# A change to a kernel

A Trainium2 kernel in Tile. Each change is traced through the code before it is run; then its result is given, and at the end why.

## The inputs

From the reference program:

~~~python
D_MODEL = 1024
BATCH = 1
SEQ = 1024
DEPTH = 2
HEAD_DIM = 64
A_HEADS = 4
A_WIDTH = A_HEADS * HEAD_DIM
DILATED_PATTERNS = ((128, 1), (512, 4), (2048, 16))
ALIBI_MAX_EXP = 8.0
B_HEADS = 6
B_Q_RANK = 256
B_KV_RANK = 128
B_NOPE = 64
B_ROPE = 32
B_V = 64
B_QK = B_NOPE + B_ROPE
B_WIDTH = B_HEADS * B_V
C_HEADS = 6
C_KV_HEADS = 2
C_WIDTH = C_HEADS * HEAD_DIM
C_KV_WIDTH = C_KV_HEADS * HEAD_DIM
MIX_WIDTH = A_WIDTH + B_WIDTH + C_WIDTH
GRID_W = 64
ROPE_THETA = 10000.0
Q_BLOCK = 128
NORM_EPS = 1e-6
MASK_VALUE = -1e30
IN_SPLITS = (A_WIDTH, A_WIDTH, A_WIDTH, A_WIDTH,
             B_Q_RANK, B_KV_RANK, B_ROPE, B_WIDTH,
             C_WIDTH, C_KV_WIDTH, C_KV_WIDTH, C_WIDTH)
IN_COLS = sum(IN_SPLITS)
kernel_name = 'hybrid_dilated_mla_axial_gqa_encoder'
_drawn_inputs = setup_inputs
def setup_inputs(seed: int = 0) -> dict:
    key = jax.random.key(seed)
    ks = jax.random.split(key, 16)
    def nrm(k, shape, scale):
        return jax.random.normal(k, shape, jnp.float32) * scale
    def gain(k, shape):
        return 1.0 + 0.02 * jax.random.normal(k, shape, jnp.float32)
    return {
        'x': jax.random.normal(ks[0], (BATCH, SEQ, D_MODEL), jnp.float32),
        'norm_g': gain(ks[1], (DEPTH, D_MODEL)),
        'w_in': nrm(ks[2], (DEPTH, D_MODEL, IN_COLS), D_MODEL ** -0.5),
        'a_q_norm_g': gain(ks[3], (DEPTH, HEAD_DIM)),
        'a_k_norm_g': gain(ks[4], (DEPTH, HEAD_DIM)),
        'b_q_lat_norm_g': gain(ks[5], (DEPTH, B_Q_RANK)),
        'b_kv_lat_norm_g': gain(ks[6], (DEPTH, B_KV_RANK)),
        'w_b_q_up': nrm(ks[7], (DEPTH, B_Q_RANK, B_HEADS * B_QK), B_Q_RANK ** -0.5),
        'w_b_kv_up': nrm(ks[8], (DEPTH, B_KV_RANK, B_HEADS * (B_NOPE + B_V)), B_KV_RANK ** -0.5),
        'b_q_norm_g': gain(ks[9], (DEPTH, B_QK)),
        'b_k_norm_g': gain(ks[10], (DEPTH, B_QK)),
        'c_q_norm_g': gain(ks[11], (DEPTH, HEAD_DIM)),
        'c_k_norm_g': gain(ks[12], (DEPTH, HEAD_DIM)),
        'w_out': nrm(ks[13], (DEPTH, MIX_WIDTH, D_MODEL), MIX_WIDTH ** -0.5),
    }
def setup_inputs(seed=0):
    import zlib
    import numpy as np
    out = dict(_drawn_inputs(seed))
    spreads = {}
    factors = {'norm_g': 8.0,
     'a_q_norm_g': 8.0,
     'a_k_norm_g': 8.0,
     'b_q_lat_norm_g': 8.0,
     'b_kv_lat_norm_g': 8.0,
     'b_q_norm_g': 8.0,
     'b_k_norm_g': 8.0,
     'c_q_norm_g': 8.0,
     'c_k_norm_g': 8.0}
    for name, (base, spread) in spreads.items():
        noise = np.random.default_rng([zlib.crc32(name.encode()), seed]).standard_normal(out[name].shape)
        drawn = base * np.exp(spread * noise) if base else spread * noise
        out[name] = jnp.asarray(drawn.astype(out[name].dtype))
    for name, factor in factors.items():
        out[name] = (out[name] * factor).astype(out[name].dtype)
    return out
~~~

## The kernel

This version passes the check below. Parts that the changes do not touch are left out, as marked.

~~~python
import math
from contextlib import ExitStack
import concourse.bass as bass
import concourse.tile as tile
from concourse import mybir
from concourse._compat import with_exitstack
F32 = mybir.dt.float32
F32R = mybir.dt.float32r
I32 = mybir.dt.int32
AF = mybir.ActivationFunctionType
ALU = mybir.AluOpType
AX = mybir.AxisListType
P = 128
SEQ = 1024
NCH = SEQ // P
DEPTH = 2
EPS = 1e-6
RSQRT_SEED = 0x5F3759DF
LAT = 416
BQK = 96
AH, BH, CH = 4, 6, 6
N_U = 30
@with_exitstack
def hybrid_encoder(
    ctx: ExitStack,
# ... lines 26 to 30 left out
):
    nc = tc.nc
    V, G, A, T = nc.vector, nc.gpsimd, nc.scalar, nc.tensor
    cp = ctx.enter_context(tc.tile_pool(name="consts", bufs=1))
    sp = ctx.enter_context(tc.tile_pool(name="work", bufs=1))
    pp = ctx.enter_context(tc.tile_pool(name="psum", bufs=2, space=bass.MemoryType.PSUM))
    dp = ctx.enter_context(tc.tile_pool(name="scratch", bufs=1, space=bass.MemoryType.DRAM))
    ctx.enter_context(tc.manual_schedule())
    uid = [0]
    def nm(s):
        uid[0] += 1
        return f"{s}_{uid[0]}"
    def U(dt=F32, shape=(P, SEQ)):
        return sp.tile(list(shape), dt, tag="U", name=nm("u"), bufs=N_U)
    def QB(dt=F32, shape=(P, 1152)):
        return sp.tile(list(shape), dt, tag="QB", name=nm("qb"), bufs=8)
    def H(dt=F32, shape=(P, 512)):
        return sp.tile(list(shape), dt, tag="H", name=nm("h"), bufs=4)
    def WR(dt=F32, shape=(P, 512)):
        return sp.tile(list(shape), dt, tag="Wr", name=nm("wr"), bufs=3)
    def WH(shape=(P, 512)):
        return sp.tile(list(shape), F32R, tag="Wh", name=nm("wh"), bufs=4)
    def WL(shape=(P, 512)):
        return sp.tile(list(shape), F32R, tag="Wl", name=nm("wl"), bufs=4)
    def SM(n, tag="sm", bufs=1, dt=F32):
        return sp.tile([P, n], dt, tag=tag, name=nm(tag), bufs=bufs)
    def PS():
        return pp.tile([P, 1024], F32, tag="S", name=nm("S"), bufs=2)
    def PT():
        return pp.tile([P, 512], F32, tag="T", name=nm("T"), bufs=4)
    def PA():
        return pp.tile([P, 512], F32, tag="T", name=nm("acc"), bufs=4)
    def f32(ap):
        return ap.bitcast(F32)
    ident = cp.tile([P, P], F32, name="ident")
    nc.sync.dma_start(ident, ident_in)
    ones = cp.tile([P, P], F32, name="ones")
    V.memset(ones, 1.0)
    cosc = cp.tile([P, NCH, 64], F32, name="cosc")
    sinc = cp.tile([P, NCH, 64], F32, name="sinc")
    cosb = cp.tile([P, NCH, 32], F32, name="cosb")
    sinb = cp.tile([P, NCH, 32], F32, name="sinb")
    def load_tables():
        nc.sync.dma_start(cosb, cosb_in)
        nc.sync.dma_start(sinb, sinb_in)
        nc.sync.dma_start(cosc, cosc_in)
        nc.sync.dma_start(sinc, sinc_in)
    def rsqrt(x, n, tag):
        y = SM(n, tag + "y", 2)
        a = SM(n, tag + "a", 1)
        yi, xi = y.bitcast(I32), x.bitcast(I32)
        V.tensor_scalar(yi, xi, 1, None, ALU.logical_shift_right)
        V.tensor_scalar(yi, yi, -1, RSQRT_SEED, ALU.mult, ALU.add)
        for _ in range(3):
            V.tensor_tensor(a, y, y, ALU.mult)
            V.scalar_tensor_tensor(a, a, -0.5, x, ALU.mult, ALU.mult)
            V.scalar_tensor_tensor(y, a, 1.5, y, ALU.add, ALU.mult)
        return y
    def head_factors(ss, reps, n, r, r2, tag):
        m = NCH * reps
        t = SM(m, tag + "t", 1)
        if r is None:
            V.tensor_scalar(t, ss, 1.0 / n, EPS, ALU.mult, ALU.add)
            return rsqrt(t, m, tag)
        tv = t.rearrange("p (c h) -> p c h", h=reps)
        V.tensor_tensor(tv, ss.rearrange("p (c h) -> p c h", h=reps),
                        r2.unsqueeze(2).to_broadcast([P, NCH, reps]), ALU.mult)
        V.tensor_scalar(t, t, 1.0 / n, EPS, ALU.mult, ALU.add)
        y = rsqrt(t, m, tag)
        yv = y.rearrange("p (c h) -> p c h", h=reps)
        V.tensor_tensor(yv, yv, r.unsqueeze(2).to_broadcast([P, NCH, reps]), ALU.mult)
        return y
    flip = [0]
    def split(raw, hi, lo, eng=None):
        A.activation(hi, raw, AF.Copy)
        if eng is None:
            flip[0] ^= 1
            eng = V if flip[0] else G
        eng.tensor_tensor(lo, raw, f32(hi), ALU.subtract)
    class Stream:
        def __init__(self):
            self.todo, self.ready = [], []
        def add(self, src, shape, wide=False):
            self.todo.append((src, shape, wide))
        def fetch(self, depth):
# ... lines 116 to 130 left out
        def hold(self):
            self.todo.append(None)
        def go_on(self):
            assert self.todo.pop(0) is None
        def next(self, depth=3):
            self.fetch(1)
            piece = self.ready.pop(0)
            self.fetch(depth)
            return piece
    ws = Stream()
    def x_prepare(k, x32, g_sb, xh, xl, ss):
        hi, lo = U(F32R), U(F32R)
        A.activation(hi, x32, AF.Copy, scale=g_sb[:, k:k + 1])
        V.scalar_tensor_tensor(lo, x32, g_sb[:, k:k + 1], f32(hi), ALU.mult, ALU.subtract)
        xh.append(hi)
        xl.append(lo)
        if k == 0:
            A.activation(ss, x32, AF.Square)
        else:
            sq = QB()[:, :SEQ]
            A.activation(sq, x32, AF.Square)
            G.tensor_tensor(ss, ss, sq, ALU.add)
    def banks8():
        t0, t1, a0, a1 = PT(), PT(), PA(), PA()
        s0, s1 = PS(), PS()
        return [t0, t1, a0, a1, s0[:, :512], s0[:, 512:], s1[:, :512], s1[:, 512:]]
    def project(n, xh, xl, before=None, depth=3):
        bk = banks8()
        for k in range(8):
            if before is not None:
                before(k)
            wh, wl = ws.next(depth)
            for c in range(NCH):
                o = bk[c][:, :n]
                s = slice(c * P, (c + 1) * P)
                T.matmul(o, xh[k][:, s], wh, start=(k == 0), stop=False)
                T.matmul(o, xl[k][:, s], wh, start=False, stop=False)
                T.matmul(o, xh[k][:, s], wl, start=False, stop=(k == 7))
        return bk
    x_scr = dp.tile([SEQ, SEQ], F32, name="x_scr")
    def load_gains(l):
        g = {}
        g["x"] = sp.tile([P, 8], F32, tag="gx", name=nm("gx"), bufs=2)
        nc.sync.dma_start(g["x"], norm_g[l])
        return g
    def load_gains2(l, g):
        g["lat"] = sp.tile([P, 3], F32, tag="glat", name=nm("glat"), bufs=1)
        nc.sync.dma_start(g["lat"], lat_g[l])
        ga = sp.tile([P, 2], F32, tag="ga", name=nm("ga"), bufs=1)
        for half in range(2):
            nc.sync.dma_start(ga[64 * half:64 * half + 64, :], a_g[l].rearrange("t d -> d t"))
        gaq = sp.tile([P, 1], F32, tag="gaq", name=nm("gaq"), bufs=1)
        V.tensor_scalar(gaq, ga[:, 0:1], 0.125, None, ALU.mult)
        g["aq"], g["ak"] = gaq, ga[:, 1:2]
        gb = sp.tile([P, 2], F32, tag="gb", name=nm("gb"), bufs=1)
        V.memset(gb, 1.0)
        nc.sync.dma_start(gb[0:64, :], b_g[l, :, 0:64].rearrange("t d -> d t"))
        gbq = sp.tile([P, 1], F32, tag="gbq", name=nm("gbq"), bufs=1)
        V.tensor_scalar(gbq, gb[:, 0:1], BQK ** -0.5, None, ALU.mult)
        g["bq"], g["bk"] = gbq, gb[:, 1:2]
        gpe = sp.tile([P, 2, 32], F32, tag="gpe", name=nm("gpe"), bufs=1)
# ... lines 192 to 195 left out
        gc = sp.tile([P, 8, 64], F32, tag="gc", name=nm("gc"), bufs=1)
        V.tensor_scalar(gc[:, 0:6, :], gc2[:, 0:1, :].to_broadcast([P, 6, 64]), 0.125, None, ALU.mult)
        V.tensor_copy(gc[:, 6:8, :], gc2[:, 1:2, :].to_broadcast([P, 2, 64]))
        g["c"] = gc
    state = {}
    stores = []
    def later(f):
        stores.append(f)
    def flush(keep=2):
        while len(stores) > keep:
            stores.pop(0)()
    def layer(l, xh, xl, ss, g, bg_x):
        qa = dp.tile([SEQ, 768], F32, name=nm("qa"))
        qc = dp.tile([SEQ, 640], F32, name=nm("qc"))
        va = dp.tile([SEQ, AH, P], F32, name=nm("va"))
        vc = dp.tile([SEQ, 2, P], F32, name=nm("vc"))
        vb = dp.tile([SEQ, BH, P], F32, name=nm("vb"))
        gates = dp.tile([8, P, SEQ], F32, name=nm("gates"))
        stats2 = dp.tile([AH, 2, SEQ], F32, name=nm("stats2"))
        scale2 = dp.tile([AH, SEQ], F32, name=nm("scale2"))
        bk = project(LAT, xh, xl, bg_x)
        rawl = []
        ssq = SM(NCH, "ssq")
        sskv = SM(NCH, "sskv")
        for c in range(NCH):
            if c % 2 == 0:
                rawl.append(U(F32, (P, 2, LAT)))
            A.activation(rawl[-1][:, c % 2, :], bk[c][:, :LAT], AF.Copy)
        if l == 0:
            load_tables()
        load_gains2(l, g)
        ps = PT()
        for c in range(NCH):
            T.matmul(ps[:, c:c + 1], ss[:, c * P:(c + 1) * P], ones[:, 0:1], start=True, stop=True)
# ... lines 230 to 245 left out
        kpe = sp.tile([P, NCH, 32], F32, tag="kpe", name=nm("kpe"), bufs=1)
# ... lines 247 to 260 left out
        def v_evac(c):
            vt = QB(F32R)[:, :768].rearrange("p (h e) -> p h e", e=P)
            src = bkv[c][:, :384].rearrange("p (h d) -> p h d", d=64)
            A.activation(vt[:, :, 0:64], src, AF.Copy, scale=r[:, c:c + 1])
            V.scalar_tensor_tensor(vt[:, :, 64:128], src, r[:, c:c + 1], f32(vt[:, :, 0:64]), ALU.mult, ALU.subtract)
            later(lambda: nc.sync.dma_start(va[c * P:(c + 1) * P], f32(vt[:, 0:4, :])))
            later(lambda: nc.sync.dma_start(vc[c * P:(c + 1) * P], f32(vt[:, 4:6, :])))
# ... lines 268 to 287 left out
        for half in range(2):
# ... lines 289 to 307 left out
        for c in range(NCH):
            s = slice(c * P, (c + 1) * P)
            pk, pv = PT(), PA()
            for o, w in ((pk[:, :384], slice(0, 384)), (pv[:, :384], slice(384, 768))):
                T.matmul(o, lat_h[2][:, s], kvh[:, w], start=True, stop=False)
                T.matmul(o, lat_l[2][:, s], kvh[:, w], start=False, stop=False)
                T.matmul(o, lat_h[2][:, s], kvl[:, w], start=False, stop=True)
            kv3 = kraw[c // 2][:, c % 2, :].rearrange("p (h d) -> p h d", d=BQK)
            A.activation(kv3[:, :, 0:64], pk[:, :384].rearrange("p (h d) -> p h d", d=64), AF.Copy)
            V.tensor_copy(kv3[:, :, 64:96], kpe[:, c:c + 1, :].to_broadcast([P, BH, 32]))
            pv3 = pv[:, :384].rearrange("p (h d) -> p h d", d=64)
            vt = U(F32R)[:, :768].rearrange("p (h e) -> p h e", e=P)
            A.activation(vt[:, :, 0:64], pv3, AF.Copy)
            V.tensor_tensor(vt[:, :, 64:128], pv3, f32(vt[:, :, 0:64]), ALU.subtract)
            later(lambda c=c, vt=vt: nc.sync.dma_start(vb[c * P:(c + 1) * P], f32(vt)))
        tasks = []
        credit = [0.0]
        def run(us):
            credit[0] += us
            while tasks and credit[0] >= tasks[0][0]:
                flush()
                cost, f = tasks.pop(0)
                credit[0] -= cost
                f()
        def task(cost, f):
            tasks.append((cost, f))
        ssb = SM(2 * NCH * BH, "ssb")
        ssb4 = ssb.rearrange("p (t c h) -> p t c h", t=2, h=BH)
        bf = {}
        def b_stat(t, c):
            raw = (qraw, kraw)[t][c // 2][:, c % 2, :]
            sq = U()[:, :576]
            A.activation(sq, raw, AF.Square)
            V.tensor_reduce(ssb4[:, t, c, :], sq.rearrange("p (h d) -> p h d", d=BQK), op=ALU.add, axis=AX.X)
        def b_factor():
            t = SM(2 * NCH * BH, "bt")
            V.tensor_scalar(t, ssb, 1.0 / BQK, EPS, ALU.mult, ALU.add)
            bf["f"] = rsqrt(t, 2 * NCH * BH, "fb").rearrange("p (t c h) -> p t c h", t=2, h=BH)
        def b_norm(t, j):
            raw = (qraw, kraw)[t][j]
            v = raw.rearrange("p c (h d) -> p (c h) d", d=BQK)
            f = bf["f"][:, t, 2 * j:2 * j + 2, :].rearrange("p c h -> p (c h)")
            (G if t else V).tensor_tensor(v, v, f.unsqueeze(2).to_broadcast([P, 2 * BH, BQK]), ALU.mult)
        def b_rope(t, j):
            raw = (qraw, kraw)[t][j]
# ... lines 353 to 367 left out
        for t in (0, 1):
            for c in range(NCH):
                task(0.8, lambda t=t, c=c: b_stat(t, c))
        task(2.7, b_factor)
        for t in (0, 1):
            for j in range(4):
                task(1.3, lambda t=t, j=j: b_norm(t, j))
        for t in (0, 1):
            for j in range(4):
                task(2.5, lambda t=t, j=j: b_rope(t, j))
        def evac_raw(bk):
            tiles = []
            for c in range(NCH):
                if c % 2 == 0:
                    tiles.append(U(F32, (P, 2, 512)))
                A.activation(tiles[-1][:, c % 2, :], bk[c], AF.Copy)
            return tiles
        def hd_stat(raw, dst, j):
            sq = U()
            A.activation(sq, raw[j].rearrange("p c n -> p (c n)"), AF.Square)
            V.tensor_reduce(dst[:, 16 * j:16 * j + 16], sq.rearrange("p (h d) -> p h d", d=64), op=ALU.add, axis=AX.X)
        craw = evac_raw(project(512, xh, xl, lambda k: run(3.0)))
        ssc = SM(64, "ssa")
        cf = {}
        def c_factor():
            cf["f"] = head_factors(ssc, 8, 64, r, r2, "fa")
        def c_norm(j):
            v = craw[j].rearrange("p c (h d) -> p (c h) d", d=64)
            V.tensor_tensor(v, v, cf["f"][:, 16 * j:16 * j + 16].unsqueeze(2).to_broadcast([P, 16, 64]), ALU.mult)
            G.tensor_tensor(craw[j], craw[j],
                            g["c"].rearrange("p h d -> p (h d)").unsqueeze(1).to_broadcast([P, 2, 512]), ALU.mult)
        def c_rope(j):
            t1, t2 = U(), U()
            v = craw[j].rearrange("p c (h d) -> p c h d", d=64)
            V.tensor_tensor(t1.rearrange("p (c h d) -> p c h d", c=2, d=64), v,
                            cosc[:, 2 * j:2 * j + 2, :].unsqueeze(2).to_broadcast([P, 2, 8, 64]), ALU.mult)
            for cc in range(2):
                src = craw[j][:, cc, :].rearrange("p (h b f i) -> p h b f i", b=2, f=2, i=16)
                dst = t2[:, 512 * cc:512 * cc + 512].rearrange("p (h b f i) -> p h b f i", b=2, f=2, i=16)
                sn = sinc[:, 2 * j + cc, :].rearrange("p (b f i) -> p b f i", f=2, i=16)
                for hf in range(2):
                    V.tensor_tensor(dst[:, :, :, hf, :], src[:, :, :, 1 - hf, :],
                                    sn[:, :, hf, :].unsqueeze(1).to_broadcast([P, 8, 2, 16]), ALU.mult)
            for cc in range(2):
                o = U()
                b = 512 * cc
                V.tensor_tensor(o[:, 0:384], t1[:, b:b + 384], t2[:, b:b + 384], ALU.add)
                dup = [q[:, b + 384:b + 512].rearrange("p (h d) -> p h d", d=64).unsqueeze(2).to_broadcast([P, 2, 2, 64])
                       for q in (t1, t2)]
                V.tensor_tensor(o[:, 384:640].rearrange("p (h t d) -> p h t d", t=2, d=64), dup[0], dup[1], ALU.add)
                c = 2 * j + cc
                later(lambda c=c, o=o: nc.sync.dma_start(qc[c * P:(c + 1) * P, :], o[:, :640]))
        for j in range(4):
            task(1.2, lambda j=j: hd_stat(craw, ssc, j))
        task(2.7, c_factor)
        for j in range(4):
            task(1.2, lambda j=j: c_norm(j))
            task(4.2, lambda j=j: c_rope(j))
        r_bc = U()
        ps = PS()
        for c in range(NCH):
            d = H()[:, :P]
            V.tensor_scalar(d, ident, r[:, c:c + 1], None, ALU.mult)
            T.matmul(ps[:, c * P:(c + 1) * P], ones, d, start=True, stop=True)
        A.activation(r_bc, ps, AF.Copy)
        def gate(m, hook=None):
            ps = [PT(), PT()]
            for k in range(8):
                if k % 4 == 0:
                    wh, wl = ws.next(3)
                w = slice((k % 4) * P, (k % 4) * P + P)
                for half in range(2):
                    s = slice(half * 512, half * 512 + 512)
                    T.matmul(ps[half], wh[:, w], xh[k][:, s], start=(k == 0), stop=False)
                    T.matmul(ps[half], wh[:, w], xl[k][:, s], start=False, stop=False)
                    T.matmul(ps[half], wl[:, w], xh[k][:, s], start=False, stop=(k == 7))
                run(0.8)
                if hook is not None:
                    hook(m, k)
            for half in range(2):
                s = slice(half * 512, half * 512 + 512)
                u = H()
                V.tensor_tensor(u, ps[half], r_bc[:, s], ALU.mult)
                A.activation(u, u, AF.Silu)
                later(lambda m=m, s=s, u=u: nc.sync.dma_start(gates[m, :, s], u))
        for m in range(4):
            gate(m)
        araw = evac_raw(project(512, xh, xl, lambda k: run(3.0)))
        ssa = SM(64, "ssa")
        af = {}
        def a_factor():
            af["f"] = head_factors(ssa, 8, 64, r, r2, "fa")
        def a_norm(c):
            o = U()
            src = araw[c // 2][:, c % 2, :].rearrange("p (h d) -> p h d", d=64)
            f = af["f"][:, 8 * c:8 * c + 8]
            V.tensor_tensor(o[:, 0:256].rearrange("p (h d) -> p h d", d=64), src[:, 0:4, :],
                            f[:, 0:4].unsqueeze(2).to_broadcast([P, 4, 64]), ALU.mult)
            V.tensor_tensor(o[:, 256:768].rearrange("p (h t d) -> p h t d", t=2, d=64),
                            src[:, 4:8, :].unsqueeze(2).to_broadcast([P, 4, 2, 64]),
                            f[:, 4:8].unsqueeze(2).unsqueeze(3).to_broadcast([P, 4, 2, 64]), ALU.mult)
            later(lambda c=c, o=o: nc.sync.dma_start(qa[c * P:(c + 1) * P, :], o[:, :768]))
        for j in range(4):
            task(1.2, lambda j=j: hd_stat(araw, ssa, j))
        task(2.7, a_factor)
        for c in range(NCH):
            task(1.0, lambda c=c: a_norm(c))
        yh, yl = [None] * 8, [None] * 8
        pairs = {}
        heads = [("b", h) for h in range(BH)] + [("c", h) for h in range(CH)]
        QT, KT, VT, TAB = {}, {}, {}, {}
        def b_prep(h, t, half):
            hd = ("b", h)
            if t == 0 and half == 0:
                QT[hd] = [U(F32R), U(F32R)]
            if t == 1 and half == 0:
                KT[hd] = [U(F32R), U(F32R)]
            hi, lo = (QT, KT)[t][hd]
            ps = PT()
            for i in range(4):
                c = 4 * half + i
                T.transpose(ps[0:BQK, i * P:(i + 1) * P],
                            (qraw, kraw)[t][c // 2][:, c % 2, h * BQK:(h + 1) * BQK], ident)
            s = slice(half * 512, half * 512 + 512)
            gg = g["bk" if t else "bq"][0:BQK]
            A.activation(hi[0:BQK, s], ps[0:BQK], AF.Copy, scale=gg)
            V.scalar_tensor_tensor(lo[0:BQK, s], ps[0:BQK], gg, f32(hi[0:BQK, s]), ALU.mult, ALU.subtract)
        def load_tok(src, col, half):
            t = WR(F32, (P, 4, P))
            nc.sync.dma_start(t, src[half * 512:(half + 1) * 512, col:col + P].rearrange("(c p) d -> p c d", p=P))
            return t
        def transpose4(tok):
            ps = PT()
            for i in range(4):
                T.transpose(ps[:, i * P:(i + 1) * P], tok[:, i, :], ident)
            return ps
        def scaled_split(hi, lo, ps, rows, gg):
            if gg is None:
                A.activation(hi, ps[rows], AF.Copy)
                V.tensor_tensor(lo, ps[rows], f32(hi), ALU.subtract)
            else:
                A.activation(hi, ps[rows], AF.Copy, scale=gg[rows])
                V.scalar_tensor_tensor(lo, ps[rows], gg[rows], f32(hi), ALU.mult, ALU.subtract)
        LO, HI = slice(0, 64), slice(64, 128)
        toks = {}
        def q_load(kind, src, pair, half):
            toks[kind, "q", pair, half] = load_tok(src, pair * P, half)
        def q_prep(kind, pair, half, gg):
            if half == 0:
                for i in range(2):
                    QT[kind, 2 * pair + i] = U(F32R)
            ps = transpose4(toks.pop((kind, "q", pair, half)))
            toks[kind, "qt", pair, half] = ps
            q_prep2(kind, pair, half, gg, 0)
        def q_prep2(kind, pair, half, gg, i):
            s = slice(half * 512, half * 512 + 512)
            q = QT[kind, 2 * pair + i]
            ps = toks[kind, "qt", pair, half]
            hi, lo = (HI, LO) if i else (LO, HI)
            scaled_split(q[hi, s], q[lo, s], ps, hi, gg)
        def k_load(kind, src, col, kv, half):
            toks[kind, "k", kv, half] = load_tok(src, col + kv * P, half)
        def k_prep(kind, kv, half, gg):
            if half == 0:
                KT[kind, kv] = [(QB(F32R)[:, :SEQ] if kind == "a" else U(F32R)) for _ in range(2)]
            ps = transpose4(toks.pop((kind, "k", kv, half)))
            s = slice(half * 512, half * 512 + 512)
            hi, lo = KT[kind, kv]
            scaled_split(hi[:, s], lo[:, s], ps, slice(0, P), gg)
        def v_load(src, hd):
            kind, h = hd
            t = (QB if kind == "c" else U)(F32R)[:, :SEQ].rearrange("p (c e) -> p c e", e=P)
            VT[hd] = t
            nc.sync.dma_start(f32(t), src[:, h, :].rearrange("(c p) e -> p c e", p=P))
        def v_block(hd, j):
            kind, h = hd
            return VT[hd if kind == "b" else ("c", h // 3)][:, j, :]
        Pt, Sx = {}, {}
        def qk(hd, c):
            kind, h = hd
            s = slice(c * P, (c + 1) * P)
            ps = PS()
            if kind == "b":
                (qh, ql), (kh, kl) = QT[hd], KT[hd]
                terms = [(qh[0:BQK], kh[0:BQK]), (ql[0:BQK], kh[0:BQK]), (qh[0:BQK], kl[0:BQK])]
            else:
                kh, kl = KT["c", h // 3]
                terms = [(QT[hd], kh), (QT[hd], kl)]
# ... lines 556 to 562 left out
        def soft(hd, c):
            ps, nmax = Sx.pop((hd, c))
            p = U()
            den = SM(1, "den", 6)
            A.activation(p, ps, AF.Exp, bias=nmax, accum_out=den)
            Pt[hd, c] = (p, den)
        def norm(hd, c):
            p, den = Pt[hd, c]
            rec = SM(1, "rec", 6)
            V.reciprocal(rec, den)
            G.tensor_scalar(p, p, rec, 1.0, ALU.mult, ALU.mult)
        accs, PTs = {}, {}
        def split_pt(ps):
            ph, pl = WH(), WL()
            A.activation(ph, ps, AF.Copy)
            V.tensor_tensor(pl, ps, f32(ph), ALU.subtract)
            return ph, pl
        def tv_t(hd, half, j):
            ps = PT()
            for i in range(4):
                T.transpose(ps[:, i * P:(i + 1) * P], Pt[hd, 4 * half + i][0][:, j * P:(j + 1) * P], ident)
            PTs[hd, half, j] = split_pt(ps)
            if j == 7:
                for i in range(4):
                    Pt.pop((hd, 4 * half + i))
        def tv_v(hd, half, j):
            if j == 0:
                accs[hd, half] = PA()
            acc = accs[hd, half]
            ph, pl = PTs.pop((hd, half, j))
            w = v_block(hd, j)
            T.matmul(acc, w, ph, start=(j == 0), stop=False)
            T.matmul(acc, w, pl, start=False, stop=(j == 7))
        def feat(hd):
            kind, h = hd
            n = h + {"a": 0, "b": AH, "c": AH + BH}[kind]
            return n // 2, n % 2
        def gate_load(fc):
            gt = U()
            nc.sync.dma_start(gt, gates[fc])
            pairs[fc] = [U(), gt]
        def fin_gate(fc, half):
            y, gt = pairs[fc]
            w = slice(half * 512, half * 512 + 512)
            G.tensor_tensor(y[:, w], y[:, w], gt[:, w], ALU.mult)
        def fin_split(fc, half):
            y, _ = pairs[fc]
            w = slice(half * 512, half * 512 + 512)
            if half == 0:
                yh[fc], yl[fc] = U(F32R), U(F32R)
            else:
                pairs.pop(fc)
            A.activation(yh[fc][:, w], y[:, w], AF.Copy)
            G.tensor_tensor(yl[fc][:, w], y[:, w], f32(yh[fc][:, w]), ALU.subtract)
        def tv_end(hd, half):
            acc = accs.pop((hd, half))
            fc, par = feat(hd)
            if fc not in pairs:
                gate_load(fc)
            rows = slice(64 * par, 64 * par + 64)
            y = pairs[fc][0]
            t0, t1 = H(), H()
            A.activation(t0[rows], acc[LO], AF.Copy)
            A.activation(t1[rows], acc[HI], AF.Copy)
            G.tensor_tensor(y[rows, half * 512:half * 512 + 512], t0[rows], t1[rows], ALU.add)
        Vs, Vcl, Sa, Pa, Xa, Xe = {}, {}, {}, {}, {}, {}
        def a_load_v(h):
            vs = QB(F32R)[:, :1152].rearrange("p (b e) -> p b e", e=P)
            nc.sync.dma_start(f32(vs[0:64, 0, :]), va[0:64, h, :])
            nc.sync.dma_start(f32(vs[:, 1:8, :]), va[64:960, h, :].rearrange("(b p) e -> p b e", p=P))
            nc.sync.dma_start(f32(vs[0:64, 8, :]), va[960:1024, h, :])
            vcl = QB(F32R)[:, :SEQ].rearrange("p (r s e) -> p r s e", r=4, s=2)
            for rr in range(4):
                nc.sync.dma_start(f32(vcl[:, rr]), va[:, h, :].rearrange("(s p r) e -> r p s e", p=P, r=4)[rr])
            Vs[h], Vcl[h] = vs, vcl.rearrange("p r s e -> p (r s) e")
        def a_load_tab(h):
            tab = sp.tile([P, 768], F32, tag="tab", name=nm("tab"), bufs=2)
            nc.sync.dma_start(tab, bias_in[h])
            TAB[h] = tab
        def a_win(n):
            k0 = 128 * n - 64
            return k0, (64 if n == 0 else 0), (192 if n == 7 else 256)
        def a_s(h, m):
            if m == 0:
                Xa[h] = sp.tile([P, 2, 24], F32, tag="st", name=nm("st"), bufs=3)
# ... lines 648 to 673 left out
        def a_exp(h, n):
            _, a, b = a_win(n)
            pt = Pa[h, n // 2][:, n % 2, :]
            nmx, den = Xa[h][:, 0], Xa[h][:, 1]
            A.activation(pt[:, a:b], pt[:, a:b], AF.Exp, bias=nmx[:, n:n + 1], scale=-1.0,
                         accum_out=den[:, n:n + 1])
            A.activation(pt[:, 256:512], pt[:, 256:512], AF.Exp, bias=nmx[:, 16 + n:17 + n], scale=-1.0,
                         accum_out=den[:, 16 + n:17 + n])
        def a_x1(h):
            st = Xa[h]
            dst = stats2[h].rearrange("t (s p r) -> p t r s", p=P, r=4)
            for i in range(2):
                nc.sync.dma_start(dst[:, i], st[:, i, 16:24].rearrange("p (r s) -> p r s", s=2))
            for i in range(2):
                nc.sync.dma_start(st[:, i, 8:16], stats2[h, i].rearrange("(c p) -> p c", p=P))
        def a_x2(h):
            st = Xa[h]
            mm, e = SM(8, "mm", 2), SM(16, "e", 2)
            ev = e.rearrange("p (w c) -> p w c", w=2)
            V.tensor_tensor(mm, st[:, 0, 0:8], st[:, 0, 8:16], ALU.min)
            V.tensor_tensor(ev, mm.unsqueeze(1).to_broadcast([P, 2, 8]),
                            st[:, 0, 0:16].rearrange("p (w c) -> p w c", w=2), ALU.subtract)
            Xe[h] = e
        def a_x3(h):
            A.activation(Xe[h], Xe[h], AF.Exp)
# ... lines 699 to 711 left out
        def a_norm_w(h, n):
            pt = Pa[h, n // 2][:, n % 2, :]
            a, b = (64 if n == 0 else 0), (192 if n == 7 else 256)
            G.tensor_scalar(pt[:, a:b], pt[:, a:b], Xa[h][0][:, n:n + 1], 1.0, ALU.mult, ALU.mult)
        def a_norm_c(h, n):
            pt = Pa[h, n // 2][:, n % 2, :]
            G.tensor_scalar(pt[:, 256:512], pt[:, 256:512], Xa[h][1][:, n:n + 1], 1.0, ALU.mult, ALU.mult)
        def a_t(h, i):
            ps = PT()
            def pw(n):
                return Pa[h, n // 2][:, n % 2, :]
# ... lines 723 to 743 left out
        def a_v(h, i):
# ... lines 745 to 760 left out
            if i == 5:
                accs["a", h, 1] = PA()
            def mm(half, q0, w, rows, cols, start=False, stop=False):
                o = accs["a", h, half][LO, q0 * P:q0 * P + (cols.stop - cols.start)]
                T.matmul(o, w[rows, LO], ph[rows, cols], start=start, stop=False, skip_group_check=True)
                T.matmul(o, w[rows, LO], pl[rows, cols], start=False, stop=False, skip_group_check=True)
                T.matmul(o, w[rows, HI], ph[rows, cols], start=False, stop=stop, skip_group_check=True)
# ... lines 768 to 801 left out
        LAG_D = 12
# ... lines 803 to 805 left out
        def put(s, f, pri=5):
            at_slot.setdefault(s, []).append((pri, len(at_slot.get(s, [])), f))
        for i, hd in enumerate(heads):
# ... lines 809 to 814 left out
        def a_slot(k):
            return base_a + AS0 + 2 * k
# ... lines 817 to 833 left out
        for i, hd in enumerate(heads):
# ... lines 835 to 845 left out
        for h in range(AH):
# ... lines 847 to 850 left out
            if h % 2:
                for half in range(2):
                    put(base_a + AT0 + 8 * h + 10 + half, lambda h=h, half=half: fin_gate(h // 2, half), 6)
                    put(base_a + AT0 + 8 * h + 12 + half, lambda h=h, half=half: fin_split(h // 2, half), 6)
        turns = (-21, -19, -17, -13)
        for i, hd in enumerate(heads):
            kind, h = hd
            s = start[hd]
            if kind == "b":
                put(s - 18 if h else s - 6, lambda hd=hd: v_load(vb, hd), 8)
                for t in (0, 1):
                    for half in range(2):
                        put(s + turns[2 * t + half], lambda h=h, t=t, half=half: b_prep(h, t, half), 7)
                continue
            if h % 2 == 0:
                for half in range(2):
                    at = s + turns[half]
                    put(at - 8, lambda h=h, half=half: q_load("c", qc, h // 2, half), 8)
                    put(at, lambda h=h, half=half: q_prep("c", h // 2, half, None), 7)
                    put(at + 1, lambda h=h, half=half: q_prep2("c", h // 2, half, None, 1), 7)
            if h % 3 == 0:
                for half in range(2):
                    at = s + turns[2 + half]
                    put(at - 8, lambda h=h, half=half: k_load("c", qc, 384, h // 3, half), 8)
                    put(at, lambda h=h, half=half: k_prep("c", h // 3, half, None), 7)
                put(s - 18, lambda h=h: v_load(vc, ("c", h // 3)), 8)
        for h in range(AH):
            s = a_slot(4 * h)
            if h % 2 == 0:
                for half in range(2):
                    at = s - 9 + 2 * half
                    put(at - 6, lambda h=h, half=half: q_load("a", qa, h // 2, half), 8)
                    put(at, lambda h=h, half=half: q_prep("a", h // 2, half, g["aq"]), 7)
                    put(at + 1, lambda h=h, half=half: q_prep2("a", h // 2, half, g["aq"], 1), 7)
            for half in range(2):
                at = s - 4 + 2 * half
                put(at - 6, lambda h=h, half=half: k_load("a", qa, 256, h, half), 8)
                put(at, lambda h=h, half=half: k_prep("a", h, half, g["ak"]), 7)
            put(s - 8, lambda h=h: a_load_tab(h), 8)
            put(base_a + AT0 + 8 * h - 8, lambda h=h: a_load_v(h), 8)
        def slot(s):
            for _, _, f in sorted(at_slot.pop(s, []), key=lambda e: e[:2]):
                f()
        def slots(upto):
            while state["slot"] < upto:
                slot(state["slot"])
                state["slot"] += 1
        state["slot"] = min(at_slot)
        def hook(m, k):
            slots(8 * (m - 7) + k - 9 + state["lead"])
        state["lead"] = 0
        for m in range(4, 8):
            gate(m, hook)
        run(1e9)
        flush(0)
        end = max(at_slot)
# ... lines 907 to 913 left out
        def out_part(ps, w2, ks):
            for k in ks:
                wh, wl = w2[k // 4]
                w = slice((k % 4) * P, (k % 4) * P + P)
                for half in range(2):
                    s = slice(half * 512, half * 512 + 512)
                    T.matmul(ps[:, s], wh[:, w], yh[k][:, s], start=(k == 0), stop=False)
                    T.matmul(ps[:, s], wh[:, w], yl[k][:, s], start=False, stop=False)
                    T.matmul(ps[:, s], wl[:, w], yh[k][:, s], start=False, stop=(k == 7))
        def out_end(m, ps):
            xr = QB()[:, :SEQ]
            nc.sync.dma_start(xr, x_t[m * P:(m + 1) * P, :] if l == 0 else x_scr[m * P:(m + 1) * P, :])
            V.tensor_tensor(xr, ps, xr, ALU.add)
            if l + 1 < DEPTH:
                nc.sync.dma_start(x_scr[m * P:(m + 1) * P, :], xr)
                x_prepare(m, xr, ng["x"], nxh, nxl, nss)
            else:
                nc.sync.dma_start(out_t[m * P:(m + 1) * P, :], xr)
# ... lines 932 to 965 left out
    xh, xl = [], []
    ss = QB()[:, :SEQ]
    loaded = []
    def x_load(k):
        while len(loaded) < min(k + 3, 8):
            i = len(loaded)
            t = QB()[:, :SEQ]
            nc.sync.dma_start(t, x_t[i * P:(i + 1) * P, :])
            loaded.append(t)
    def bring(k):
        x_load(k)
        while len(xh) < min(k + 2, 8):
            i = len(xh)
            x_prepare(i, loaded[i], g["x"], xh, xl, ss)
    for l in range(DEPTH):
        xh, xl, ss, g = layer(l, xh, xl, ss, g, bring if l == 0 else None)
_INS = ["x_t", "norm_g", "w_lat", "w_v", "w_a", "w_c", "w_g", "w_q_up", "w_kv_up", "w_out",
# ... lines 983 to 987 left out
    def rot(pos):
        ang = pos[:, None] * freqs[None, :]
        c, s = np.cos(ang), np.sin(ang)
        return np.concatenate([c, c], 1), np.concatenate([-s, s], 1)
    def lay(a):
        return np.ascontiguousarray(a.reshape(NCH, P, -1).transpose(1, 0, 2).astype(np.float32))
    cb, sb = rot(t)
    cr, sr = rot(np.floor(t / 64).astype(np.float32))
    cc, sc = rot(np.mod(t, 64).astype(np.float32))
# ... lines 997 to 1010 left out
    return dict(ident=np.eye(P, dtype=np.float32), cosc=lay(cosc), sinc=lay(sinc),
                cosb=lay(cb), sinb=lay(sb), bias=bias)
def _layout(x, norm_g, w_in, a_q_norm_g, a_k_norm_g, b_q_lat_norm_g, b_kv_lat_norm_g,
            w_b_q_up, w_b_kv_up, b_q_norm_g, b_k_norm_g, c_q_norm_g, c_k_norm_g, w_out):
    import numpy as np
    L = DEPTH
    w_in = np.asarray(w_in)
    w_out = np.asarray(w_out)
    kv = np.asarray(w_b_kv_up).reshape(L, P, BH, 2, 64).transpose(0, 1, 3, 2, 4).reshape(L, P, 768)
    gcols = np.concatenate([w_in[:, :, 768:1024], w_in[:, :, 1440:1824], w_in[:, :, 2464:2848]], 2)
    def blocks(w):
        return w.reshape(L, 8, P, 8, P).transpose(0, 3, 2, 1, 4)
# ... lines 1023 to 1041 left out
def kernel(**inputs):
# ... lines 1043 to 1047 left out
    for name, a in _layout(**inputs).items():
        arrays[f"in_{name}_dram"] = a
        args.append(nc.dram_tensor(f"in_{name}_dram", a.shape, mybir.dt.from_np(a.dtype), kind="ExternalInput").ap())
    args.append(nc.dram_tensor("out_0_dram", (SEQ, SEQ), F32, kind="ExternalOutput").ap())
# ... lines 1052 to 1056 left out
~~~

## The check

Each version is built for the chip and then run in the instruction-level simulator with its race detector on. The run must end, and the outputs must be finite and agree with the reference within bounds. A version can fail by a data race, a semaphore race, a deadlock, NaN or inf, wrong values, a read of memory that it has not written, or a refusal by the build. The simulator fills memory that was never written with NaN and refuses most reads of bytes that still belong to an earlier tile. Tile gives a tile its slot at its first write; tiles of one tag take their slots in the order in which the code first writes them, while other ready work may be reordered; a deadlock over slots is found when the kernel is built.

## Change 1, to the kernel above

~~~diff
--- before.py
+++ after.py
@@ -19,7 +19,7 @@
 LAT = 416
 BQK = 96
 AH, BH, CH = 4, 6, 6
-N_U = 30
+N_U = 29
 @with_exitstack
 def hybrid_encoder(
     ctx: ExitStack,
@@ -45,7 +45,7 @@
     def QB(dt=F32, shape=(P, 1152)):
         return sp.tile(list(shape), dt, tag="QB", name=nm("qb"), bufs=8)
     def H(dt=F32, shape=(P, 512)):
-        return sp.tile(list(shape), dt, tag="H", name=nm("h"), bufs=4)
+        return sp.tile(list(shape), dt, tag="H", name=nm("h"), bufs=6)
     def WR(dt=F32, shape=(P, 512)):
         return sp.tile(list(shape), dt, tag="Wr", name=nm("wr"), bufs=3)
     def WH(shape=(P, 512)):
@@ -205,8 +205,8 @@
         while len(stores) > keep:
             stores.pop(0)()
     def layer(l, xh, xl, ss, g, bg_x):
-        qa = dp.tile([SEQ, 768], F32, name=nm("qa"))
-        qc = dp.tile([SEQ, 640], F32, name=nm("qc"))
+        qk_a = dp.tile([2, 4, P, SEQ], F32, name=nm("qk_a"))
+        qk_c = dp.tile([2, 4, P, SEQ], F32, name=nm("qk_c"))
         va = dp.tile([SEQ, AH, P], F32, name=nm("va"))
         vc = dp.tile([SEQ, 2, P], F32, name=nm("vc"))
         vb = dp.tile([SEQ, BH, P], F32, name=nm("vb"))
@@ -322,15 +322,21 @@
             later(lambda c=c, vt=vt: nc.sync.dma_start(vb[c * P:(c + 1) * P], f32(vt)))
         tasks = []
         credit = [0.0]
-        def run(us):
+        def run(us, turns=True):
             credit[0] += us
-            while tasks and credit[0] >= tasks[0][0]:
+            i = 0
+            while i < len(tasks) and credit[0] >= tasks[i][0]:
+                if tasks[i][2] and not turns:
+                    i += 1
+                    continue
                 flush()
-                cost, f = tasks.pop(0)
+                cost, f, _ = tasks.pop(i)
                 credit[0] -= cost
                 f()
-        def task(cost, f):
-            tasks.append((cost, f))
+            if not tasks:
+                credit[0] = 0.0
+        def task(cost, f, on_pe=False):
+            tasks.append((cost, f, on_pe))
         ssb = SM(2 * NCH * BH, "ssb")
         ssb4 = ssb.rearrange("p (t c h) -> p t c h", t=2, h=BH)
         bf = {}
@@ -382,11 +388,26 @@
                     tiles.append(U(F32, (P, 2, 512)))
                 A.activation(tiles[-1][:, c % 2, :], bk[c], AF.Copy)
             return tiles
+        def turn(raw, dst, pair, half, gg):
+            ps = PT()
+            for i in range(4):
+                c = 4 * half + i
+                T.transpose(ps[:, i * P:(i + 1) * P], raw[c // 2][:, c % 2, pair * P:(pair + 1) * P], ident)
+            hi, lo = H(F32R), H(F32R)
+            if gg is None:
+                A.activation(hi, ps, AF.Copy)
+                V.tensor_tensor(lo, ps, f32(hi), ALU.subtract)
+            else:
+                A.activation(hi, ps, AF.Copy, scale=gg)
+                V.scalar_tensor_tensor(lo, ps, gg, f32(hi), ALU.mult, ALU.subtract)
+            s = slice(half * 512, half * 512 + 512)
+            later(lambda: nc.sync.dma_start(dst[0, pair, :, s], f32(hi)))
+            later(lambda: nc.sync.dma_start(dst[1, pair, :, s], f32(lo)))
         def hd_stat(raw, dst, j):
             sq = U()
             A.activation(sq, raw[j].rearrange("p c n -> p (c n)"), AF.Square)
             V.tensor_reduce(dst[:, 16 * j:16 * j + 16], sq.rearrange("p (h d) -> p h d", d=64), op=ALU.add, axis=AX.X)
-        craw = evac_raw(project(512, xh, xl, lambda k: run(3.0)))
+        craw = evac_raw(project(512, xh, xl, lambda k: run(3.0, False)))
         ssc = SM(64, "ssa")
         cf = {}
         def c_factor():
@@ -408,21 +429,16 @@
                 for hf in range(2):
                     V.tensor_tensor(dst[:, :, :, hf, :], src[:, :, :, 1 - hf, :],
                                     sn[:, :, hf, :].unsqueeze(1).to_broadcast([P, 8, 2, 16]), ALU.mult)
-            for cc in range(2):
-                o = U()
-                b = 512 * cc
-                V.tensor_tensor(o[:, 0:384], t1[:, b:b + 384], t2[:, b:b + 384], ALU.add)
-                dup = [q[:, b + 384:b + 512].rearrange("p (h d) -> p h d", d=64).unsqueeze(2).to_broadcast([P, 2, 2, 64])
-                       for q in (t1, t2)]
-                V.tensor_tensor(o[:, 384:640].rearrange("p (h t d) -> p h t d", t=2, d=64), dup[0], dup[1], ALU.add)
-                c = 2 * j + cc
-                later(lambda c=c, o=o: nc.sync.dma_start(qc[c * P:(c + 1) * P, :], o[:, :640]))
+            V.tensor_tensor(craw[j].rearrange("p c n -> p (c n)"), t1, t2, ALU.add)
         for j in range(4):
             task(1.2, lambda j=j: hd_stat(craw, ssc, j))
         task(2.7, c_factor)
         for j in range(4):
             task(1.2, lambda j=j: c_norm(j))
-            task(4.2, lambda j=j: c_rope(j))
+            task(4.4, lambda j=j: c_rope(j))
+            if j % 2:
+                for pair in range(4):
+                    task(0.7, lambda j=j, pair=pair: turn(craw, qk_c, pair, j // 2, None), True)
         r_bc = U()
         ps = PS()
         for c in range(NCH):
@@ -452,26 +468,22 @@
                 later(lambda m=m, s=s, u=u: nc.sync.dma_start(gates[m, :, s], u))
         for m in range(4):
             gate(m)
-        araw = evac_raw(project(512, xh, xl, lambda k: run(3.0)))
+        araw = evac_raw(project(512, xh, xl, lambda k: run(3.0, False)))
         ssa = SM(64, "ssa")
         af = {}
         def a_factor():
             af["f"] = head_factors(ssa, 8, 64, r, r2, "fa")
-        def a_norm(c):
-            o = U()
-            src = araw[c // 2][:, c % 2, :].rearrange("p (h d) -> p h d", d=64)
-            f = af["f"][:, 8 * c:8 * c + 8]
-            V.tensor_tensor(o[:, 0:256].rearrange("p (h d) -> p h d", d=64), src[:, 0:4, :],
-                            f[:, 0:4].unsqueeze(2).to_broadcast([P, 4, 64]), ALU.mult)
-            V.tensor_tensor(o[:, 256:768].rearrange("p (h t d) -> p h t d", t=2, d=64),
-                            src[:, 4:8, :].unsqueeze(2).to_broadcast([P, 4, 2, 64]),
-                            f[:, 4:8].unsqueeze(2).unsqueeze(3).to_broadcast([P, 4, 2, 64]), ALU.mult)
-            later(lambda c=c, o=o: nc.sync.dma_start(qa[c * P:(c + 1) * P, :], o[:, :768]))
+        def a_norm(j):
+            v = araw[j].rearrange("p c (h d) -> p (c h) d", d=64)
+            V.tensor_tensor(v, v, af["f"][:, 16 * j:16 * j + 16].unsqueeze(2).to_broadcast([P, 16, 64]), ALU.mult)
         for j in range(4):
             task(1.2, lambda j=j: hd_stat(araw, ssa, j))
         task(2.7, a_factor)
-        for c in range(NCH):
-            task(1.0, lambda c=c: a_norm(c))
+        for j in range(4):
+            task(1.2, lambda j=j: a_norm(j))
+            if j % 2:
+                for pair in range(4):
+                    task(0.7, lambda j=j, pair=pair: turn(araw, qk_a, pair, j // 2, g["aq"] if pair < 2 else g["ak"]), True)
         yh, yl = [None] * 8, [None] * 8
         pairs = {}
         heads = [("b", h) for h in range(BH)] + [("c", h) for h in range(CH)]
@@ -492,48 +504,20 @@
             gg = g["bk" if t else "bq"][0:BQK]
             A.activation(hi[0:BQK, s], ps[0:BQK], AF.Copy, scale=gg)
             V.scalar_tensor_tensor(lo[0:BQK, s], ps[0:BQK], gg, f32(hi[0:BQK, s]), ALU.mult, ALU.subtract)
-        def load_tok(src, col, half):
-            t = WR(F32, (P, 4, P))
-            nc.sync.dma_start(t, src[half * 512:(half + 1) * 512, col:col + P].rearrange("(c p) d -> p c d", p=P))
-            return t
-        def transpose4(tok):
-            ps = PT()
-            for i in range(4):
-                T.transpose(ps[:, i * P:(i + 1) * P], tok[:, i, :], ident)
-            return ps
-        def scaled_split(hi, lo, ps, rows, gg):
-            if gg is None:
-                A.activation(hi, ps[rows], AF.Copy)
-                V.tensor_tensor(lo, ps[rows], f32(hi), ALU.subtract)
-            else:
-                A.activation(hi, ps[rows], AF.Copy, scale=gg[rows])
-                V.scalar_tensor_tensor(lo, ps[rows], gg[rows], f32(hi), ALU.mult, ALU.subtract)
         LO, HI = slice(0, 64), slice(64, 128)
-        toks = {}
-        def q_load(kind, src, pair, half):
-            toks[kind, "q", pair, half] = load_tok(src, pair * P, half)
-        def q_prep(kind, pair, half, gg):
-            if half == 0:
-                for i in range(2):
-                    QT[kind, 2 * pair + i] = U(F32R)
-            ps = transpose4(toks.pop((kind, "q", pair, half)))
-            toks[kind, "qt", pair, half] = ps
-            q_prep2(kind, pair, half, gg, 0)
-        def q_prep2(kind, pair, half, gg, i):
-            s = slice(half * 512, half * 512 + 512)
-            q = QT[kind, 2 * pair + i]
-            ps = toks[kind, "qt", pair, half]
-            hi, lo = (HI, LO) if i else (LO, HI)
-            scaled_split(q[hi, s], q[lo, s], ps, hi, gg)
-        def k_load(kind, src, col, kv, half):
-            toks[kind, "k", kv, half] = load_tok(src, col + kv * P, half)
-        def k_prep(kind, kv, half, gg):
-            if half == 0:
-                KT[kind, kv] = [(QB(F32R)[:, :SEQ] if kind == "a" else U(F32R)) for _ in range(2)]
-            ps = transpose4(toks.pop((kind, "k", kv, half)))
-            s = slice(half * 512, half * 512 + 512)
-            hi, lo = KT[kind, kv]
-            scaled_split(hi[:, s], lo[:, s], ps, slice(0, P), gg)
+        def q_load(src, hd, first):
+            n = hd[1]
+            t = QT[hd] = U(F32R)
+            rows = slice(64 * (n % 2), 64 * (n % 2) + 64)
+            for i, half in enumerate((LO, HI)):
+                nc.sync.dma_start(f32(t[half, :]), src[i, first + n // 2, rows, :])
+        def k_load(src, hd, first):
+            n = hd[1]
+            rows = slice(64 * (n % 2), 64 * (n % 2) + 64)
+            KT[hd] = [(QB(F32R)[:, :SEQ] if hd[0] == "a" else U(F32R)) for _ in range(2)]
+            for i in range(2):
+                for half in (LO, HI):
+                    nc.sync.dma_start(f32(KT[hd][i][half, :]), src[i, first + n // 2, rows, :])
         def v_load(src, hd):
             kind, h = hd
             t = (QB if kind == "c" else U)(F32R)[:, :SEQ].rearrange("p (c e) -> p c e", e=P)
@@ -862,31 +846,15 @@
                     for half in range(2):
                         put(s + turns[2 * t + half], lambda h=h, t=t, half=half: b_prep(h, t, half), 7)
                 continue
-            if h % 2 == 0:
-                for half in range(2):
-                    at = s + turns[half]
-                    put(at - 8, lambda h=h, half=half: q_load("c", qc, h // 2, half), 8)
-                    put(at, lambda h=h, half=half: q_prep("c", h // 2, half, None), 7)
-                    put(at + 1, lambda h=h, half=half: q_prep2("c", h // 2, half, None, 1), 7)
+            put(s - 22, lambda hd=hd: q_load(qk_c, hd, 0), 8)
             if h % 3 == 0:
-                for half in range(2):
-                    at = s + turns[2 + half]
-                    put(at - 8, lambda h=h, half=half: k_load("c", qc, 384, h // 3, half), 8)
-                    put(at, lambda h=h, half=half: k_prep("c", h // 3, half, None), 7)
+                put(s - 20, lambda h=h: k_load(qk_c, ("c", h // 3), 3), 8)
                 put(s - 18, lambda h=h: v_load(vc, ("c", h // 3)), 8)
         for h in range(AH):
             s = a_slot(4 * h)
-            if h % 2 == 0:
-                for half in range(2):
-                    at = s - 9 + 2 * half
-                    put(at - 6, lambda h=h, half=half: q_load("a", qa, h // 2, half), 8)
-                    put(at, lambda h=h, half=half: q_prep("a", h // 2, half, g["aq"]), 7)
-                    put(at + 1, lambda h=h, half=half: q_prep2("a", h // 2, half, g["aq"], 1), 7)
-            for half in range(2):
-                at = s - 4 + 2 * half
-                put(at - 6, lambda h=h, half=half: k_load("a", qa, 256, h, half), 8)
-                put(at, lambda h=h, half=half: k_prep("a", h, half, g["ak"]), 7)
-            put(s - 8, lambda h=h: a_load_tab(h), 8)
+            put(s - 8, lambda h=h: q_load(qk_a, ("a", h), 0), 8)
+            put(s - 7, lambda h=h: k_load(qk_a, ("a", h), 2), 8)
+            put(s - 6, lambda h=h: a_load_tab(h), 8)
             put(base_a + AT0 + 8 * h - 8, lambda h=h: a_load_v(h), 8)
         def slot(s):
             for _, _, f in sorted(at_slot.pop(s, []), key=lambda e: e[:2]):
~~~

### Trace

1. Hunks in order.
- `N_U` 30→29; tag H 4→6 slots.
- DRAM `qa`, `qc` become `qk_a`, `qk_c` of [2, 4, P, SEQ].
- `run` gains `turns` and can skip tasks flagged `on_pe`; `credit` resets when the list empties; `task` stores triples.
- New `turn`: one PSUM tile of tag T, two H tiles, two deferred stores.
- Both 512-wide `project` calls use `run(3.0, False)`.
- `c_rope` writes its sum back into `craw[j]`; eight turns are queued for c.
- `a_norm` works in place per pair of chunks; eight turns are queued for a.
- `load_tok`, `transpose4`, `scaled_split`, `q_prep`, `q_prep2`, `k_prep` go; `q_load`, `k_load` become DMAs straight into QT and KT.
- The c and a `put` slots move; `a_load_tab` moves from s-8 to s-6.

2. Space. One U slot is 1024·4 = 4096 B per partition and two H slots are 2·2048 = 4096 B. The sum does not change.

3. Indices for c. `craw` has 512 columns: six q heads, then two k heads, so pairs 0..2 are q and pair 3 is k. `q_load(qk_c, hd, 0)` reads pair n//2 = 0..2; `k_load(qk_c, ("c", h // 3), 3)` reads pair 3 with rows 0:64 or 64:128. For a, pairs 0,1 are q and 2,3 are k; `first` is 0 and 2, n is 0..3. In `turn`, half 0 touches `raw[0]`, `raw[1]` and is queued after j=1; half 1 touches `raw[2]`, `raw[3]` after j=3. Every [i, pair, row, column] that is loaded is stored once by some turn.

4. Does the row layout of Q change the result? Before, an odd head held hi in rows 64:128 and lo in 0:64. Now every head holds hi below and lo above. For c, `terms = [(QT[hd], kh), (QT[hd], kl)]` contracts all 128 rows, and `k_load` puts the same 64 rows of kh (then kl) in both halves. The sum (qh+ql)·kh+(qh+ql)·kl is the same. For a, the use in `a_s` is left out. The old layout differed by head parity, so a full-row contraction is consistent with the printed lines, but it is not shown.

5. Values. `V.tensor_tensor(craw[j]..., t1, t2, ALU.add)` has [P, 1024] on all three; t1 and t2 are complete before it. `af["f"][:, 16*j:16*j+16]` has 16 = 2 chunks × 8 heads, matching "(c h)". `g["aq"]` is [P,1] with the gain loaded in both 64-row halves, so a pair of heads gets the right gain. DMAs use `f32(...)` on the SBUF end and the DRAM tiles are F32, so no cast is asked of the sync queue, which the Trainium skill allows only from GpSimd.

6. Are the lambdas in `turn` bound late? `dst`, `pair`, `s`, `hi`, `lo` are locals of one call, so each call has its own. The outer tuple `turns` is a different scope from the parameter of `run`.

7. PSUM. `project` holds all four T tiles and both S tiles; a turn inside it would ask for a fifth T tile whose release is written later. `run(3.0, False)` skips flagged tasks, which closes that. In a gate, two T tiles are held and a turn takes a third, freed by its own ScalarE and VectorE reads. Those two reads of one bank are ordered because VectorE reads `f32(hi)`, which ScalarE wrote. No collision.

8. Skipping reorders tasks: is any needed order lost? Turns read only their own `raw` tiles, and later c_norm/c_rope tasks touch higher j. No lost order.

9. Credit by hand. b tasks: 16·0.8+2.7+8·1.3+8·2.5 = 45.9. c: 4.8+2.7+4·5.6+5.6 = 35.5. a: 4.8+2.7+4.8+5.6 = 17.9. Total 99.3. Supply: 24 (c project), 25.6 (gates 0..3), 24 (a project), 25.6 (gates 4..7) = 99.2. The list therefore does not empty before `run(1e9)`.

10. H slots. `flush()` runs only before a task and leaves two stores. A turn then makes four pending; a gate end adds two `u` tiles, so six H tiles may be waiting on unissued stores, exactly the six slots. Could a second gate end come without a flush? Each gate gives 6.4 and the dearest task is 4.4, so at least one task runs per gate while the list is not empty, and step 9 keeps it so. Gate 4: starts with 2.2; k=0 runs four turns (2.8 of 3.0); `c_rope(3)` runs near k=6; a turn at k=7; pending 4, then 6. Gate 5 k=0 has at least 0.8, so a turn runs after a flush. Gate 7 ends with at most six, and `run(1e9)` flushes before its next allocation. The margin is zero, but it closes.

11. U slots around the a project: xh and xl 16, `r_bc` 1, `craw` 4, `araw` 4 = 25 of 29. `craw` is freed by the last c turns early in gate 5. Hooks in gates 4..7 reach slot -3. If b head 0 starts at 0 and head 1 at 8 (the starts are left out), QT0 comes in gate 5, KT0 and QT1 in gate 6: 16+1+4+6 = 27; the load of v1 makes 28. `araw[0]`, `araw[1]` are freed by the turn at gate 7 k=1, before KT1 at slot -9: 26+2 = 28. v0 at slot -6: 29. With all of `xh` and `xl` still counted as held, that is `N_U`. Is a third head's QT inside the gates? The starts that would show it are left out. It fits under that assumption.

12. The 8 `vt` tiles of the kv loop are U too, with stores unflushed: 16+2 (`lat_h[2]`, `lat_l[2]`)+8 = 26, plus kvh and kvl if they are U (left out), 28. Fits.

13. Late phase. c QT is one U per head at s-22 where two came at s-21; c KT comes at s-20 instead of s-17, so up to two more U tiles are live for three slots around c head 3. a KT (QB) comes at s-7 instead of s-4. Starts and other users there are left out. A DMA that waits for a slot holds up the sync queue; a cycle needs the release to depend on that queue or on a later tile of the same tag, which no printed line shows.

14. Loads before stores? Every load is later than before: a from s-15..s-8, c from s-29..s-22. The old last `qa` stores also waited until `flush(0)`, with half 1 loaded at s-13, so s-8 is after that flush. c turns finish in gate 5, and later flushes in gates 5 and 6 issue their stores, well ahead of c heads that follow six b heads. DRAM tiles are tracked, so the load waits for the store.

15. Weighing. No certain fault appears. The riskiest new access is the pair of H tiles in `turn` held by deferred stores; `flush()` inside `run` together with six slots closes it. The remaining doubt is slot exhaustion of U or QB at left-out starts, which would be a deadlock. The forecast is a pass.

Verdict before the run: it passes the check (chance of passing: 73 in 100).

### Result

The version passed the check.

## Why change 1 passed

A near version deadlocked:

~~~text
DeadlockException: Deadlock detected!
Tile T_370_2069 (needed by I-2070, InstMatmult from kernel.py::389) is waiting for a slot of tag 'T' of pool 'psum' (bufs=4); all of that tag's slots are held by T_341_1871, T_342_1872, acc_343_1873, acc_344_1874.
If the tiles on a line above must be live at the same time, raise bufs= for their tag or give some of them another tag.
  line 1014, in kernel: with tile.TileContext(nc) as tc:
~~~

From that version to this one:

~~~diff
--- before.py
+++ after.py
@@ -323,13 +323,19 @@
         tasks = []
         credit = [0.0]
-        def run(us):
+        def run(us, turns=True):
             credit[0] += us
-            while tasks and credit[0] >= tasks[0][0]:
+            i = 0
+            while i < len(tasks) and credit[0] >= tasks[i][0]:
+                if tasks[i][2] and not turns:
+                    i += 1
+                    continue
                 flush()
-                cost, f = tasks.pop(0)
+                cost, f, _ = tasks.pop(i)
                 credit[0] -= cost
                 f()
-        def task(cost, f):
-            tasks.append((cost, f))
+            if not tasks:
+                credit[0] = 0.0
+        def task(cost, f, on_pe=False):
+            tasks.append((cost, f, on_pe))
         ssb = SM(2 * NCH * BH, "ssb")
         ssb4 = ssb.rearrange("p (t c h) -> p t c h", t=2, h=BH)
@@ -402,5 +408,5 @@
             A.activation(sq, raw[j].rearrange("p c n -> p (c n)"), AF.Square)
             V.tensor_reduce(dst[:, 16 * j:16 * j + 16], sq.rearrange("p (h d) -> p h d", d=64), op=ALU.add, axis=AX.X)
-        craw = evac_raw(project(512, xh, xl, lambda k: run(3.0)))
+        craw = evac_raw(project(512, xh, xl, lambda k: run(3.0, False)))
         ssc = SM(64, "ssa")
         cf = {}
@@ -433,5 +439,5 @@
             if j % 2:
                 for pair in range(4):
-                    task(0.7, lambda j=j, pair=pair: turn(craw, qk_c, pair, j // 2, None))
+                    task(0.7, lambda j=j, pair=pair: turn(craw, qk_c, pair, j // 2, None), True)
         r_bc = U()
         ps = PS()
@@ -463,5 +469,5 @@
         for m in range(4):
             gate(m)
-        araw = evac_raw(project(512, xh, xl, lambda k: run(3.0)))
+        araw = evac_raw(project(512, xh, xl, lambda k: run(3.0, False)))
         ssa = SM(64, "ssa")
         af = {}
@@ -478,5 +484,5 @@
             if j % 2:
                 for pair in range(4):
-                    task(0.7, lambda j=j, pair=pair: turn(araw, qk_a, pair, j // 2, g["aq"] if pair < 2 else g["ak"]))
+                    task(0.7, lambda j=j, pair=pair: turn(araw, qk_a, pair, j // 2, g["aq"] if pair < 2 else g["ak"]), True)
         yh, yl = [None] * 8, [None] * 8
         pairs = {}
~~~

The riskiest point is a `turn` inside the second `project(512, ...)`. `banks8()` takes two `PT` and two `PA` tiles, which are all four slots of tag `T`, and they stay live until `evac_raw` reads them after the `k == 7` matmuls. A `turn` opens with `ps = PT()`, a fifth tile of that tag.

The credit shows that c turns come due there. The first project and gates 0 to 3 supply 49.6, against 45.9 for the b tasks. So three `hd_stat` tasks run, and the second project reaches `c_rope(1)` and the four turns behind it.

The near version ran them. Its message names a `T` tile wanted by an `InstMatmult` (`kernel.py::389`, which by the line numbers of the hunks is the `T.transpose` line of `turn`), with the slots held by two `T` and two `acc` tiles, the set that `banks8()` takes. Those slots could be freed only by instructions written later.

Here `if tasks[i][2] and not turns:` together with `run(3.0, False)` on `araw` and `True` on the c turns skips them until gate 4. There two `T` tiles are held by the gate and a turn is a third. The rule comes from the message and the code: a tile waits while all `bufs` slots of its tag are held. The first project's `False` guards nothing yet, as no turn is queued.

The trace in hindsight. Step 7 decided it: it named the fifth `T` tile and the line that prevents it, which is what the near run shows. Step 15 ranked the pair of H tiles as the riskiest access, while the near version broke on the T tile of step 7. The recount agrees: 99.3 of task cost against 99.2 of credit, 2.2 at the start of gate 4, a c turn at its `k=7`, and the fourth a turn at gate 7 `k=1`. Step 10's six H tiles in six slots therefore hold with no spare.

Steps 4, 11, 12 and 13 rested on left-out lines or assumed starts. The pass settles, for this build, that U, QB and H slots suffice and that the new Q layout suits `a_s`. It settles nothing about the chip, which is not run.

To carry over. When queued work that allocates a PSUM tile can be called from inside a loop that holds every slot of that tag, compute from the credit which tasks come due there and check that those tasks are skipped until the slots can be released.
